# A change to a kernel

A Trainium2 kernel in raw Bass. Each change is traced through the code before it is run; then its result is given, and at the end why.

## The inputs

From the reference program:

~~~python
D_MODEL = 1024
BATCH = 1
SEQ = 128
DEPTH = 1
DEC_BATCH = 1
DEC_SEQ = 512
PAST_LEN = 128
GRID_W = 64
H_ATT = 8
HEAD_DIM = 64
D_ATT = H_ATT * HEAD_DIM
D_HYENA = 512
D_MIX = D_ATT + D_HYENA
D_IN = 3 * D_ATT + 3 * D_HYENA
NA_ROWS = 8
NA_COLS = 16
Q_BLOCK = 128
SHORT_CONV = 3
FILTER_BANDS = 16
EMB_DIM = 1 + 2 * FILTER_BANDS
FILTER_FF = 64
DECAY_TARGET = 1e-2
FAST_DECAY_PCT = 0.3
SLOW_DECAY_PCT = 1.5
MIN_DECAY = math.log(DECAY_TARGET) / SLOW_DECAY_PCT
MAX_DECAY = math.log(DECAY_TARGET) / FAST_DECAY_PCT
N_GROUPS = 4
EXPERTS_PER_GROUP = 4
N_EXPERTS = N_GROUPS * EXPERTS_PER_GROUP
TOP_K = 2
D_EXPERT = 512
N_MOD = 6
EPS = 1e-6
NEG_INF = -1e30
kernel_name = "hybrid_na_hyena_hmoe_diffusion_step"
f32 = jnp.float32
~~~

The reference program's inputs, by name, type and shape:

~~~text
x_prompt: float32 [1, 128, 1024]
x_sample: float32 [1, 512, 1024]
cache_k: float32 [1, 1, 128, 8, 64]
cache_v: float32 [1, 1, 128, 8, 64]
c: float32 [1, 1024]
c_ctx: float32 [1024]
w_ada: float32 [1, 1024, 6144]
b_ada: float32 [1, 6144]
norm1_g: float32 [1, 1024]
w_in: float32 [1, 1024, 3072]
rpb: float32 [1, 8, 15, 31]
conv_w: float32 [1, 3, 1536]
conv_b: float32 [1, 1536]
filt_w1: float32 [1, 33, 64]
filt_b1: float32 [1, 64]
filt_w2: float32 [1, 64, 64]
filt_b2: float32 [1, 64]
filt_w3: float32 [1, 64, 1024]
filt_freq: float32 [1, 64]
hyena_skip: float32 [1, 512]
gnorm_att: float32 [1, 512]
gnorm_hyena: float32 [1, 512]
w_out: float32 [1, 1024, 1024]
norm2_g: float32 [1, 1024]
router_grp_w: float32 [1, 1024, 4]
router_grp_b: float32 [1, 4]
router_exp_w: float32 [1, 1024, 16]
router_exp_b: float32 [1, 16]
w_gate: float32 [1, 16, 1024, 512]
w_up: float32 [1, 16, 1024, 512]
w_down: float32 [1, 16, 512, 1024]
final_g: float32 [1024]
~~~

## The kernel

This version passes the check below. Parts that the changes do not touch are left out, as marked.

~~~python
import math
from contextlib import ExitStack
import numpy as np
import concourse.bass as bass
from concourse import mybir
F32 = mybir.dt.float32
F16 = mybir.dt.float16
F32R = mybir.dt.float32r
I32 = mybir.dt.int32
U32 = mybir.dt.uint32
ALU = mybir.AluOpType
ACT = mybir.ActivationFunctionType
AX = mybir.AxisListType.X
P = 128
D = 1024
KT = D // P
LAT, CTX = 512, 128
TOK = LAT + CTX
NT = TOK // P
CT = NT - 1
H, DH = 8, 64
CH = 512
CB = CH // P
GRID_W, NA_ROWS, NA_COLS = 64, 8, 16
ROWS = LAT // GRID_W
# ... lines 26 to 40 left out
WQ, WK, WV, WX0, WX1, WVH = range(6)
HY = [WVH, WX1, WX0]
# ... lines 43 to 47 left out
PAIRS = H // 2
def heads(v):
    return 2 * v, 2 * v + 1
STEPS = PAIRS * NT + 9
# ... lines 52 to 55 left out
        21: [("wa", 4, 0)], 22: [("wa", 4, 1)]}
ROUTE_BEHIND_VALUES = {PAIRS * NT: 2}
ROUTER_STEP = 9
LOGITS_AT = {13: 0, 17: 1, 21: 2}
# ... lines 60 to 65 stand in the diff
        return []
    return (FILL[v - 1] if v == LATE_STEP + 1 else []) + FILL.get(v, [])
def stat_of(v):
    return v // PAIRS - 1 if v > PAIRS and v % PAIRS == 2 and v // PAIRS <= NT else None
PHASES = (2, 0, 3, 1)
def psum_jobs():
    jobs = []
    turn = [0, 0]
    def add(name, eng, bank=None):
        if bank is None:
            bank = turn[0] % 6
            turn[0] += 1
        jobs.append((name, bank, eng))
    def add_route(b):
        for g in range(2):
            add(("xrT", b, g), "act", 5 + turn[1] % 2)
# ... lines 82 to 105 left out
    for c in range(3):
        for cb in range(CB):
# ... lines 108 to 110 left out
        if c == 0:
# ... lines 112 to 114 left out
            for pair in range(2):
                add(("hyp", c, pair), "act")
    for t in range(NT):
        add(("zT", t), "act")
    for ri in range(2):
        add(("ufp", ri), "dve")
    for ri in range(2):
# ... lines 122 to 146 stand in the diff
            add(("rsh",), "dve", 7)
        for f in FILL.get(v, ()):
            if f[0] == "h2":
                add_route(f[1])
            else:
                add(f, "dve", 5 + turn[1] % 2)
                turn[1] += 1
        if 1 <= v <= PAIRS * NT and v % PAIRS == 0:
            add(("o", v // PAIRS - 1), "dve", 4)
# ... lines 156 to 168 left out
        if 0 <= v < PAIRS * NT:
# ... lines 170 to 179 left out
for _name, _bank, _eng in JOBS:
    if _name not in LATER.values():
        while _name is not None:
            ORD[_name] = 1 + sum(1 for n in ORD if JOBS[JOB[n]][2] == _eng)
# ... lines 184 to 191 stand in the diff
NCH = len(CHUNKS)
CHUNK = {c: i for i, c in enumerate(CHUNKS)}
ARRIVED = [16 * IN_SLOT[:i + 1].count(IN_SLOT[i]) for i in range(NCH)]
# ... lines 195 to 203 stand in the diff
TABLES = FORWARD + 2 * 2 * 2 * HALF
FRONT = 3 * P
def last_jobs():
    out = []
    for c in CHUNKS:
        if c[0] == "ada":
            out.append(("ada", c[1]) if c[2] == ADA_PARTS - 1 else None)
        elif c[0] == "tables":
            out.append(("inv", CB - 1))
        elif c[0] == "wout":
            out.append(("wa", NT - 1, c[1]))
        elif c[1] in HY:
            out.append(("hyp", HY.index(c[1]), 1))
        else:
            out.append({WQ: ("qp", 1), WK: ("kp", 1), WV: ("V", NT - 1)}[c[1]])
    return out
LAST_JOB = last_jobs()
def program(nc, a, outs):
    ctx = ExitStack()
    with ctx:
# ... lines 224 to 251 left out
        def at(kb, *shape):
            n = int(np.prod(shape))
            v = big[:, int(kb * KB):int(kb * KB) + n]
            if len(shape) == 1:
                return v
            names = "abcd"[:len(shape)]
            return v.rearrange(f"p ({' '.join(names)}) -> p {' '.join(names)}",
                               **{x: s for x, s in zip(names[1:], shape[1:])})
# ... lines 260 to 265 left out
        mw3 = at(137.75, 2, CH)
        mh = [at(141.75, TOK), at(144.25, TOK)]
        K, Kp = at(147, 2, 2, 2, CH), at(163, 2, CH)
        kodd = [at(129.5, 2, CH), at(178, 2, CH)]
        mtmp = [at(167, TOK), at(169.5, TOK)]
        xn = at(178, NT, D)
        UW = 644
# ... lines 273 to 276 left out
        zt = at(178, NT, CH)
        SD = at(0, 2, 2, 2, CH)
        uodd = [at(135, 2, CH), at(139, 2, CH)]
        ytmp = at(178, 2, 2, CH)
# ... lines 281 to 287 stand in the diff
        base = at(147, H, NA_ROWS, 3 * NA_COLS)
        Tm = at(159, 3, 512)
        pr = at(0, 4, 512)
# ... lines 291 to 296 left out
        gt1 = at(178, 2, D)
# ... lines 298 to 301 left out
        xrT, last_xrT = at(12, KT, P), at(0, KT, P)
# ... lines 303 to 315 left out
        g2row = at(196, 512)
        ckT = sb("ckT", [P, CB, P])
        craw = at(102, CH)
        cv = at(165, CH)
# ... lines 320 to 338 left out
        pair = sb("pair", [P, 2, 5, NT], F16)
# ... lines 340 to 350 left out
        ss = sb("ss", [P, 8, NT])
# ... lines 352 to 384 left out
        in_mlp, in_w3, iota_ok, dec_ok, in_cond, in_small, in_x, in_base, in_ctx = (
            sem(n) for n in ("in_mlp", "in_w3", "channel_numbers_ok", "decay_ok", "in_cond", "in_small", "in_x", "in_base", "in_ctx"))
# ... lines 387 to 390 left out
        m_out = [sem("m_row_out1"), sem("m_row_out2")]
        ada_used, scond_ok = sem("ada_chunk_used"), sem("scond_cleared")
        w3n_ok = sem("w3_negated")
        gt1_in, g2_in, sh2_in, tail_in = sem("gt1_in"), sem("g2_in"), sem("sh2_in"), sem("tail_in")
# ... lines 395 to 401 left out
        y_ok = sem("y_ok")
        hyo_ok, hsq_ok, hg_ok = sem("hyo_ok"), sem("hsq_ok"), sem("hyena_gained")
        hrt = sem("h_root")
        kv_out = sem("kv_out")
# ... lines 406 to 415 left out
        epsb = sb("epsb", [P, 1])
        turns = sb("frequency_in_turns", [P, 1])
        att_ok = sem("att_ok")
        hy_rt, x1_ok = sem("hyena_root"), sem("last_x1_ok")
# ... lines 420 to 439 left out
        g2row_in, pn_ok = sem("g2row_in"), sem("probs_normed")
# ... lines 441 to 449 left out
        def full(eng, *name):
            eng.wait_ge(pe_full, JOB[name] + 1)
            return bank[JOBS[JOB[name]][1]]
        def have(eng, *name):
            eng.wait_ge(drained[JOBS[JOB[name]][2]], ORD[name])
        def drain(ins, *name):
            return ins.then_inc(drained[JOBS[JOB[name]][2]], 1)
# ... lines 457 to 459 left out
        def win_high(act, c, r):
            i = PROJ[c][1]
            act.wait_ge(chunk_in[IN_SLOT[i]], ARRIVED[i])
            act.copy(WP[c][r][:, :], slot[IN_SLOT[i]][:, r * QW:(r + 1) * QW]).then_inc(wp_high, 1)
# ... lines 464 to 498 left out
        def turned_half(eng, copy, b, g):
# ... lines 500 to 502 left out
            drain(copy(turned_to(b)[:, 4 * g:4 * g + 4, :].rearrange("p a b -> p (a b)"), bk[:, :]), "xrT", b, g)
# ... lines 504 to 520 left out
        def _(sp):
# ... lines 522 to 539 left out
            for kt in range(2):
                sp.dma_start(K[:, kt, 0].rearrange("p b n -> p (b n)"),
                             a["dft"][:, TABLES + kt * 2 * CH:TABLES + (kt + 1) * 2 * CH]).then_inc(in_fwd, 16)
            load_chunk(2)
            load_chunk(3)
# ... lines 545 to 551 stand in the diff
            sp.dma_start(y_dram.rearrange("(p a) (b n) -> p (a b) n", p=P, n=P),
                         zeros.unsqueeze(1).broadcast_to([P, 2 * TOK * D // P // P, P])).then_inc(table_zero, 16)
            sp.wait_ge(m_out[1], 64)
            for c in range(2):
# ... lines 556 to 589 left out
            sp.wait_ge(p_ok, PAIRS * NT * 2)
# ... lines 591 to 638 left out
            def store_tiles(again):
                for t in range(NT):
                    sp.wait_ge(f_ok, again * NT + t + 1)
                    sp.dma_start(outs["y"][t * P:(t + 1) * P, :], yab[:, t, 1, :]).then_inc(f_out, 16)
# ... lines 643 to 657 left out
            sp.wait_ge(kv_out, 32)
        @block.gpsimd
        def _(pool):
# ... lines 661 to 690 left out
            def rows_of(dst, c, v, s_in):
                pool.dma_start(dst, m_dram[c:c + 1, v * D:(v + 1) * D].rearrange("a n -> (a n)")
                               .partition_broadcast(P)).then_inc(s_in, 16)
            def bias(u):
# ... lines 695 to 712 left out
                cols = slice(n * 512, (n + 1) * 512)
                pool.tensor_tensor(x[:, b, cols], x[:, b, cols], wtmp[:, (ADDED[f] - 1) % 2, :], ALU.add).then_inc(wt2_ok, 1)
            def store_h2(b):
                pool.wait_ge(h2_ok, 2 * b + 2)
# ... lines 717 to 729 stand in the diff
                        rows_of(SH2[c], c, 3, sh2_in)
                for f in FILL.get(v - 1, ()):
                    if f[0] != "h2" and ADDED[f] <= len(SUMS) - 2:
                        add_up(f)
                for u in heads(v + 2) if v >= 0 else (3,):
                    if u < CT * H:
                        bias(u)
                if v % PAIRS == 3 and 0 <= v // PAIRS - 2 < NT - 1:
                    store_h2(v // PAIRS - 2)
# ... lines 739 to 786 left out
        def _(act):
# ... lines 788 to 793 left out
            act.dma_start(craw, a["ck"]).then_inc(in_ctx, 16)
# ... lines 795 to 797 left out
            def load_bias(g):
                act.dma_start(b_buf[g], a["b_ada"][g]).then_inc(b_in[g], 16)
# ... lines 800 to 803 left out
            for layer in range(2):
                n = (FF, P)[layer]
                for i, (lo, hi) in enumerate(((0, LAT), (LAT, TOK))):
                    act.wait_ge(sin_arg, 2 * layer + i + 1)
                    act.activation(mh[layer][0:n, lo:hi], mtmp[0][0:n, lo:hi], ACT.Sin, scale=TURN).then_inc(sin_ok, 1)
                if layer == 0:
                    b = full(act, "ckT")
                    drain(act.copy(ckT[:, :, :].rearrange("p a b -> p (a b)"), b[:, :]), "ckT")
            act.wait_ge(iota_ok, 1)
            act.wait_ge(in_mlp, 16)
            for t in range(NT):
                act.activation(dec[:, t, :], dec[:, NT - 1, :], ACT.Exp, scale=decay[:, 0, t:t + 1],
                               bias=decay[:, 1, t:t + 1]).then_inc(dec_ok, 1)
# ... lines 817 to 821 left out
            act.activation(ss[:, 1, :], ss[:, 0, :], ACT.Sqrt, bias=epsb[:, :]).then_inc(x_rt, 1)
            act.wait_ge(x_rs, 1)
            for t in range(NT):
                act.activation(xn[:, t, :], x[:, t, :], ACT.Copy, scale=ss[:, 2, t:t + 1]).then_inc(xn_ok, 1)
            def odd_half(kt, ri):
                b = full(act, "kf", kt, ri, 1)
                drain(act.copy(kodd[kt][:, ri, :], b[:, :]), "kf", kt, ri, 1)
# ... lines 829 to 832 left out
            for k in range(1, KT, 2):
                b = full(act, "xT", k)
                drain(act.activation(hT[:, k, 0:LAT], b[:, :], ACT.Identity, scale=mcol[:, 0, k, 0:1],
                                     bias=mcol[:, 1, k, 0:1]), "xT", k)
# ... lines 837 to 839 left out
            for j in range(4):
                k = 4 + j
                ins = act.activation(hT[:, k, LAT:TOK], b[:, j * P:(j + 1) * P], ACT.Identity, scale=mcol[:, 0, k, 1:2],
                                     bias=mcol[:, 1, k, 1:2])
            drain(ins, "xTp", 1)
            for k in range(KT):
                have(act, "xT", k)
                act.copy(hTh[:, k, 0:LAT], hT[:, k, 0:LAT]).then_inc(hTh_ok, 1)
# ... lines 848 to 851 left out
            act.copy(hTh[:, :, LAT:TOK], hT[:, :, LAT:TOK]).then_inc(hTh_ok, 1)
            odd_half(0, 1)
            for ri in range(2):
                b = full(act, "kfp", ri)
                drain(act.copy(Kp[:, ri, :], b[:, :]), "kfp", ri)
            def conv_input(c, cb):
# ... lines 858 to 862 left out
                dst = ustrip[:, cb, 1:1 + LAT].rearrange("p (r b c) -> p b r c", r=ROWS, c=NA_COLS)
                drain(act.copy(dst[:, 0:CT - 1], b[:, 0:FRONT].rearrange("p (b r c) -> p b r c", r=ROWS, c=NA_COLS)), "hy", c, cb)
# ... lines 865 to 868 left out
            def conv_rest(c, pair):
                two = slice(2 * pair, 2 * pair + 2)
                b = full(act, "hyp", c, pair)[:, :].rearrange("p (a n) -> p a n", a=2)
                dst = ustrip[:, two, 1:1 + LAT].rearrange("p a (r b c) -> p b a r c", r=ROWS, c=NA_COLS)
                act.copy(dst[:, CT - 1], b[:, :, 0:P].rearrange("p a (r c) -> p a r c", c=NA_COLS))
                drain(act.copy(ustrip[:, two, LAT + 2:LAT + 2 + CTX], b[:, :, P:P + CTX]), "hyp", c, pair)
                have(act, "hyp", c, pair)
                for d in range(2 * pair, 2 * pair + 2):
                    dst = (z[:, d], ctmp[:, d % 2], x0[:, d])[c][:, 0:UW - 3]
                    if c == 1 and d >= 2:
                        act.wait_ge(z_ok, d - 1)
                    act.activation(dst, ustrip[:, d, 1:UW - 2], ACT.Identity, scale=cwb[:, HYROW[c], d, 1:2],
                                   bias=cwb[:, HYROW[c], d, 3:4]).then_inc(tap_ok, 1)
# ... lines 882 to 892 left out
            for t in range(NT):
                b = full(act, "zT", t)
                drain(act.copy(zt[:, t, :], b[:, :]), "zT", t)
            for r in range(2, 4):
                win_high(act, 3, r)
            for ri in range(2):
                for r in (2, 3):
                    b = full(act, "uf", ri, r)
                    drain(act.copy(uodd[ri][:, r - 2, :], b[:, :]), "uf", ri, r)
            def store_rows(g):
                for q in range(4):
                    n = (4 * g + q) * 512
                    act.dma_start(m_dram[:, n:n + 512], mrow[g][q * QUAD:q * QUAD + 2, :]).then_inc(m_out[g - 1], 16)
            full(act, "uf", 1, 1)
            load_bias(1)
            have(act, "uf", 1, 1)
            def hyena_gain():
                act.wait_ge(hyo_ok, CB)
                for cb in range(CB):
                    act.activation(sq[:, cb, :], hyoT[:, cb, :], ACT.Square).then_inc(hsq_ok, 1)
                act.wait_ge(hsq_ok, CB)
# ... lines 914 to 949 stand in the diff
                b, h = u // H, u % H
                n = P * (1 + len(key_tiles(b)))
                have(act, "s", u)
                if u >= 4:
                    full(act, "pt", u - 4)
                act.activation(pr[:, u % 4, 0:n], sc[:, u % 4, 0:n], ACT.Exp, bias=nmx[:, u % 4:u % 4 + 1], scale=-1.0,
                               accum_out=rsum[:, u % 4:u % 4 + 1]).then_inc(p_ok, 1)
            def probs_turned(u):
                nk = 1 + len(key_tiles(u // H))
# ... lines 959 to 961 left out
                drain(act.copy(PT[:, u % 2, 0:nk, :].rearrange("p a b -> p (a b)"), b[:, 0:nk * P]), "pt", u)
# ... lines 963 to 965 left out
            def x1_square(b):
                act.wait_ge(wt2_ok, ADDED[("wa", b, 1)])
                act.activation(sq_out, x[:, b, :], ACT.Square, scale=1.0 / 32.0,
                               accum_out=ss[:, 0, b:b + 1]).then_inc(x1_sq, 1)
            def last_x1_square(half, dst, done):
# ... lines 971 to 982 stand in the diff
                        att_squares(b)
                    if 0 <= b - 1 < NT - 1:
                        x1_square(b - 1)
                    elif b - 1 == NT - 1:
                        last_x1_square(0, ss[:, 7, 0:1], x1_half)
                        turned_half(act, act.copy, NT - 1, 0)
                        turned_half(act, act.copy, NT - 2, 0)
                        last_x1_square(1, ss[:, 0, NT - 1:NT], x1_sq)
                        turned_half(act, act.copy, NT - 1, 1)
                if v > PAIRS and v % PAIRS == 2 and b == NT:
                    act.wait_ge(x1_half, 2)
                    act.wait_ge(x1_sq, NT)
                    act.activation(ss[:, 1, NT - 1:NT], ss[:, 0, NT - 1:NT], ACT.Sqrt, bias=ss[:, 7, 0:1]).then_inc(n_rt, 1)
                elif v > PAIRS and v % PAIRS == 2 and 0 <= b - 1 < NT:
                    act.wait_ge(x1_sq, b)
                    act.activation(ss[:, 1, b - 1:b], ss[:, 0, b - 1:b], ACT.Sqrt, bias=epsb[:, :]).then_inc(n_rt, 1)
# ... lines 999 to 1010 left out
            for b in (NT - 2, NT - 1):
                bk = full(act, "rp", b)
                drain(act.copy(rparts[:, b % 2, :], bk[:, 0:P]), "rp", b)
# ... lines 1014 to 1021 left out
            def high_parts(w, n, s, freed, count, quarters=range(4)):
# ... lines 1023 to 1028 left out
                for r in quarters:
# ... lines 1030 to 1036 left out
                    act.copy(WH[:, high_half(w, s), r, :], quarter(n, s, w, r)).then_inc(high_ok[w], 1)
            def rows_high(n):
                for g in range(2):
                    act.wait_ge(xgT_full, n * 2 + (g + 1))
                    act.copy(xgTh[:, 4 * g:4 * g + 4, :].rearrange("p a b -> p (a b)"), bank[g][:, :]).then_inc(xh_ok, 1)
            def results(n, s):
# ... lines 1043 to 1045 left out
                act.activation(yout[:, s, 512:1024], bank[6][:, :], ACT.Copy, scale=1.0 / W_SCALE).then_inc(y_cp, 1)
# ... lines 1047 to 1076 left out
            def hidden_high(n):
# ... lines 1078 to 1080 left out
                act.copy(turned_hidden(n)[0][:, :, :].rearrange("p a b -> p (a b)"), bank[4][:, :]).then_inc(hh_ok, 1)
            def kept_high(n, s):
                act.wait_ge(used[2], n * 4 + 4)
                for h in range(2):
                    act.activation(yH[s][:, h * 512:(h + 1) * 512], kept_bank(s, h), ACT.Copy, scale=1.0 / W_SCALE).then_inc(yH_ok, 1)
# ... lines 1086 to 1094 left out
            def roots(again):
                for t in range(NT):
                    act.wait_ge(x_final, again * NT + t + 1)
                    link(act.activation(sqd, yab[:, t, 1, :], ACT.Square, scale=1.0 / 32.0, accum_out=ss[:, 0, t:t + 1]))
                    act.activation(ss[:, 1, t:t + 1], ss[:, 0, t:t + 1], ACT.Sqrt, bias=epsb[:, :]).then_inc(f_rt, 1)
# ... lines 1100 to 1102 left out
            with act.If(v > 0):
                act.wait_ge(yL_ok, 2 * KEPT)
                act.wait_ge(f_sum, 2 * NT)
                for s in range(KEPT):
                    act.copy(yout[:, s, :], x[:, 0, :]).then_inc(y_cp, 1)
# ... lines 1108 to 1111 left out
        def _(dve):
# ... lines 1113 to 1117 left out
            dve.memset(epsb[:, :], EPS).then_inc(consts_ok, 1)
            dve.wait_ge(in_mlp, 16)
            def ada(g):
                dve.wait_ge(b_in[g], 16)
                b = full(dve, "ada", g)
                m = mrow[g]
                if g == 2:
                    dve.wait_ge(m_out[0], 64)
                drain(dve.tensor_tensor(m, b[:, :], b_buf[g], ALU.add), "ada", g)
                if g == 2:
                    dve.wait_ge(g2row_in, 16)
                    have(dve, "ada", g)
                    rows = slice(0, 2 * QUAD)
                    dve.scalar_tensor_tensor(out=m[rows], in0=m[rows], scalar=1.0, in1=g2row[rows], op0=ALU.add, op1=ALU.mult)\
                       .then_inc(g2_done, 1)
            link(dve.tensor_scalar(turns[:, :], mlp_c[:, 2:3], 1.0 / TWO_PI, None, ALU.mult))
            for layer in range(2):
                n = (FF, P)[layer]
                for i, (lo, hi) in enumerate(((0, LAT), (LAT, TOK))):
# ... lines 1137 to 1140 left out
                    drain(dve.tensor_scalar(v, b[0:n, 0:hi - lo], mlp_c[0:n, layer:layer + 1], turns[0:n, :],
# ... lines 1142 to 1152 left out
            for t in range(NT):
                dve.wait_ge(dec_ok, NT if t == NT - 1 else t + 1)
                for d, dst in enumerate((s_flt, d_flt)):
                    b = full(dve, "filt", t, d)
                    drain(dve.tensor_tensor(dst[:, t, :], b[:, :], dec[:, t, :], ALU.mult), "filt", t, d)
            dve.wait_ge(x_rt, 1)
            dve.reciprocal(ss[:, 2, :], ss[:, 1, :]).then_inc(x_rs, 1)
            def fold(kt, ri):
# ... lines 1161 to 1164 left out
                drain(dve.tensor_tensor(K[:, kt, 1, ri, :], b[:, :], odd, ALU.subtract), "kf", kt, ri, 0)
            def phase_pair(ri, r):
# ... lines 1167 to 1171 left out
                drain(ins, "uf", ri, r)
# ... lines 1173 to 1191 left out
            drain(ins, "mcol")
# ... lines 1193 to 1201 left out
            for k in range(0, KT, 2):
                b = full(dve, "xT", k)
                drain(dve.tensor_scalar(hT[:, k, 0:LAT], b[:, :], mcol[:, 0, k, 0:1], mcol[:, 1, k, 0:1],
# ... lines 1205 to 1211 left out
            drain(ins, "xTp", 0)
# ... lines 1213 to 1226 left out
            for c in range(3):
                for r in range(4 if c < 2 else 2):
                    win_low(dve, c + 1, r)
                for cb in range(CB):
                    n += 1
                    dst = (z[:, cb], ctmp[:, cb % 2], x0[:, cb])[c][:, 0:UW - 3]
# ... lines 1233 to 1239 left out
                    if c == 1:
                        dve.tensor_tensor(z[:, cb, 0:UW - 3], z[:, cb, 0:UW - 3], dst, ALU.mult).then_inc(z_ok, 1)
# ... lines 1242 to 1248 left out
            drain(dve.tensor_tensor(Kp[:, 1, :], re[:, :], Kp[:, 1, :], ALU.mult), "ufp", 0)
            drain(dve.tensor_tensor(Kp[:, 0, :], im[:, :], Kp[:, 0, :], ALU.mult), "ufp", 1)
            have(dve, "ufp", 1)
            link(dve.tensor_tensor(Kp[:, 1, :], Kp[:, 1, :], Kp[:, 0, :], ALU.add))
            dve.tensor_tensor(Kp[:, 0, :], p0, p1, ALU.subtract).then_inc(y_ok, 1)
# ... lines 1254 to 1257 left out
            for kt in range(2):
# ... lines 1259 to 1266 left out
                dve.tensor_tensor(K[:, kt, 1], SD[:, kt, 0], SD[:, kt, 1], ALU.subtract).then_inc(y_ok, 1)
                dve.wait_ge(y_ok, kt + 2)
# ... lines 1269 to 1272 left out
            for cb in range(CB):
                b = full(dve, "inv", cb)
                by_parity = "p (m a) -> p m a"
                drain(dve.scalar_tensor_tensor(out=t1[:, cb % 2, 0:LAT].rearrange(by_parity, a=2),
# ... lines 1277 to 1289 left out
            drain(ins, "invp")
            have(dve, "invp")
            for cb in range(CB):
                dve.tensor_tensor(hyoT[:, cb, LAT:TOK], t1[:, cb % 2, cb // 2 * P:cb // 2 * P + P],
                                  x0[:, cb, LAT + 1:LAT + 1 + CTX], ALU.mult).then_inc(hyo_ok, 1)
# ... lines 1295 to 1300 left out
            drain(dve.tensor_copy(ss[:, 5, :], b[:, 0:NT]), "hst")
            have(dve, "hst")
            dve.tensor_copy(rsh[:, 1, :], ss[:, 5, :]).then_inc(hrt, 1)
            ada(2)
            def scores(u):
# ... lines 1306 to 1313 left out
                drain(dve.tensor_tensor_reduce(sc[:, u % 4, 0:n], b[:, 0:n], Tm[:, u % 3, 0:n], 1.0, 3.0e38,
# ... lines 1315 to 1321 left out
            def out_tile(b):
# ... lines 1323 to 1326 left out
                drain(dve.tensor_copy(r.rearrange("p a n -> p (a n)"), bk[:, :]), "o", b)
                if b == 0:
                    dve.wait_ge(kv_out, 32)
# ... lines 1330 to 1338 left out
            def stat(b):
                bk = full(dve, "ast", b)
                drain(dve.tensor_copy(ss[:, 3, b:b + 1], bk[:, b:b + 1]), "ast", b)
# ... lines 1342 to 1358 left out
            def modulated_router():
# ... lines 1360 to 1365 left out
                drain(dve.tensor_copy(rshift[:, :], bk[0:2, 0:NG + NE]), "rsh")
# ... lines 1367 to 1376 left out
            def quarter_sums(b):
                bk = full(dve, "rp", b)
                drain(dve.tensor_copy(rparts[:, b % 2, :], bk[:, 0:P]), "rp", b)
            def logits(b):
                bk = full(dve, "rt", b)
                drain(dve.scalar_tensor_tensor(out=lg[:, b, :], in0=bk[:, 0:NG + NE], scalar=ss[:, 2, b:b + 1],
                                               in1=rbm[:, b // CT, :], op0=ALU.mult, op1=ALU.add), "rt", b)
            def weighted(f):
# ... lines 1385 to 1390 stand in the diff
                cols = slice(n * 512, (n + 1) * 512)
                drain(dve.scalar_tensor_tensor(out=w, in0=bk[:, :], scalar=rsh[:, 1 if kind == "wh" else 0, b:b + 1],
                                               in1=gt1[:, b // CT, cols], op0=ALU.mult, op1=ALU.mult), *f)
                if i > len(SUMS) - 2:
                    have(dve, *f)
                    dve.wait_ge(wt2_ok, len(SUMS) - 2)
# ... lines 1397 to 1403 stand in the diff
                    for u in heads(v + 1):
                        scores(u)
                b = v // PAIRS - 1
                if b == NT - 1 and v % PAIRS == 2:
# ... lines 1408 to 1415 left out
                if v + 1 < PAIRS * NT:
# ... lines 1417 to 1423 left out
                if v > PAIRS and v % PAIRS == 2 and 0 <= b - 1 < NT and b != NT - 1:
# ... lines 1425 to 1429 left out
                    else:
                        turned_half(dve, dve.tensor_copy, NT - 2, 1)
                        dve.wait_ge(x1_half, 1)
                        dve.tensor_tensor(ss[:, 7, 0:1], ss[:, 7, 0:1], epsb[:, :], ALU.add).then_inc(x1_half, 1)
# ... lines 1434 to 1478 left out
            drain(dve.scalar_tensor_tensor(out=rankm[:, :, :], in0=bk[:, 0:NT * NE].rearrange("p (t e) -> p t e", e=NE),
                                           scalar=1.0, in1=A[:, :, :], op0=ALU.add, op1=ALU.mult), "rank")
            have(dve, "rank")
            def slots_of(n, e, s, columns=4):
                wait_past(dve, idx_full, n - 1)
                dve.tensor_copy(pair[:, s, 1:1 + columns, :].unsqueeze(3), choice[:, 0:columns, :, bass.ds(e, 1)]).then_inc(dest_ok, 1)
# ... lines 1485 to 1576 left out
            def rest_of_routing():
# ... lines 1578 to 1597 left out
                drain(dve.tensor_reduce(most, bk[:, 0:NE], AX, ALU.max), "total")
# ... lines 1599 to 1605 left out
                for s in range(2):
                    dve.tensor_copy(pair[:, s, 2:5, :].unsqueeze(3), choice[:, 1:4, :, s:s + 1]).then_inc(parts_ok, 1)
# ... lines 1608 to 1672 left out
        def _(pe):
            def open_bank(*name):
                j = JOB[name]
                prev = [q for q in range(j) if JOBS[q][1] == JOBS[j][1]]
                if prev:
                    have(pe, *JOBS[prev[-1]][0])
                return bank[JOBS[j][1]]
            def close(ins):
                ins.then_inc(pe_full, 1)
# ... lines 1682 to 1689 left out
            def turn(out, src):
                return pe.transpose(out, src, ident[:, :])
            pe.wait_ge(consts_ok, 2)
            def ada(g, part):
                W = chunk(("ada", g, part)).rearrange("p (k n) -> p k n", n=AW)
                b = open_bank("ada", g) if part == 0 else bank[7]
                for k in range(2):
                    for q in range(4):
                        rows = slice(q * QUAD, (q + 1) * QUAD)
                        ins = pe.matmul(b[rows, :], scond[:, 2 * part + k, :], W[:, k, q * 512:(q + 1) * 512],
                                        start=part + k == 0, stop=part == ADA_PARTS - 1 and k == 1)
                if part == ADA_PARTS - 1:
                    close(ins)
                else:
                    ins.then_inc(ada_used, 1)
            pe.wait_ge(in_mlp, 16)
            for layer in range(2):
# ... lines 1707 to 1713 left out
                if layer == 0:
                    pe.wait_ge(in_ctx, 16)
# ... lines 1716 to 1763 left out
            for g in range(2):
# ... lines 1765 to 1768 left out
                close(ins)
# ... lines 1770 to 1776 left out
            def split_group(out, terms, c=None):
                for k, (l, r) in enumerate(terms):
                    if c is not None and k % 2 == 0:
                        pe.wait_ge(wp_low, 4 * c + k // 2 + 1)
                    ins = products(out, l, r, k == 0, k == len(terms) - 1)
                return ins
            def win_parts(c, k, lo, hi):
                cols = slice(k % 2 * 512 + lo, k % 2 * 512 + hi)
# ... lines 1785 to 1802 stand in the diff
                    if k % 2 == 0:
                        pe.wait_ge(wp_low, k // 2 + 1)
                    pe.wait_ge(hTl_ok, k + 1)
                    for cb in range(CB):
                        ins = products(banks[cb][:, 0:FRONT], win_parts(0, k, cb * P, (cb + 1) * P), input_parts(k, 0, FRONT),
                                       k == 0, k == KT - 1)
                        if k == KT - 1:
                            close(ins)
                for ri in range(2):
                    filter_spectrum(1, ri)
                pe.wait_ge(hTl_ok, KT + 1)
                rest = TOK - FRONT
                for cb in range(CB):
                    bp = open_bank("hyp", 0, cb // 2)
                    ins = split_group(bp[:, cb % 2 * rest:(cb % 2 + 1) * rest],
                                      [(win_parts(0, k, cb * P, (cb + 1) * P), input_parts(k, FRONT, TOK)) for k in range(KT)])
# ... lines 1819 to 1835 left out
            tables = chunk(("tables",))
# ... lines 1837 to 1841 left out
            ada(1, 3)
            project(("q",), ("qp",), 3)
            pe.wait_ge(y_ok, 3)
            for cb in range(CB):
                b = open_bank("inv", cb)
# ... lines 1847 to 1850 left out
                close(ins)
            b = open_bank("invp")
            for cb in range(CB):
                ins = group(b[:, cb * P:(cb + 1) * P], [(Kp[:, ri, cb * P:(cb + 1) * P], dftp[:, 2 + ri, :])
# ... lines 1855 to 1883 stand in the diff
                    kc = ckT[hp:hp + DH, pair, :] if b < CT else KTt[hp:hp + DH, pair, LAT:TOK]
                    ins = pe.matmul(bk[:, 0:P], QT[hp:hp + DH, pair, b * P:(b + 1) * P], kc, start=True, stop=True)
                    if not kts:
                        close(ins)
                if kts:
                    for u in heads(v):
                        hp = u % 2 * DH
                        bk = bank[JOBS[JOB[("s", u)]][1]]
                        close(pe.matmul(bk[:, P:P * (1 + len(kts))], QT[hp:hp + DH, pair, b * P:(b + 1) * P],
                                        KTt[hp:hp + DH, pair, kts[0] * P:(kts[-1] + 1) * P], start=True, stop=True))
            def turn_probs(u):
                bk = open_bank("pt", u)
                pe.wait_ge(pn_ok, u + 1)
                for j in range(1 + len(key_tiles(u // H))):
                    ins = turn(bk[:, j * P:(j + 1) * P], pr[:, u % 4, j * P:(j + 1) * P])
                close(ins)
            def values(v):
                b, pair = v // PAIRS, v % PAIRS
# ... lines 1902 to 1940 left out
            def logits(b):
# ... lines 1942 to 1944 left out
                close(pe.matmul(bk[:, 0:NG + NE], rparts[:, b % 2, :], fold4[:, :], start=True, stop=True))
# ... lines 1946 to 1949 left out
            def router_shift():
                pe.wait_ge(mcol2_in, 64)
                bk = open_bank("rsh")
                close(group(bk[0:2, 0:NG + NE], [(mcol2[:, 1, k, :], rw[:, k, :]) for k in range(KT)]))
            def mixed(f):
                kind, b, n = f
                W = chunk(("wout", n)).rearrange("p (k n) -> p k n", n=512)
                src, k0 = (attT, 0) if kind == "wa" else (hyoT, CB)
                if kind == "wa":
                    pe.wait_ge(att_ok, b + 1)
                bk = open_bank(*f)
# ... lines 1961 to 1969 stand in the diff
                    router_shift()
                for f in FILL.get(v, ()):
                    if f[0] == "h2":
# ... lines 1973 to 1975 left out
                if 1 <= v <= PAIRS * NT:
# ... lines 1977 to 2001 left out
            def numbers(n, s, columns=5):
# ... lines 2003 to 2008 left out
                group(bank[7][:, c], [(sel[:, s, t, :], pair[:, s, c, t]) for t in range(NT)]).then_inc(idx_full, 1)
# ... lines 2010 to 2149 left out
def kernel(**inp):
# ... lines 2151 to 2193 left out
    outs = {n: nc.dram_tensor("out_" + n, s, F32, kind="ExternalOutput").ap() for n, s in shapes.items()}
# ... lines 2195 to 2200 left out
~~~

## The check

Each version is built for the chip and then run in the instruction-level simulator with its race detector on. The run must end, and the outputs must be finite and agree with the reference within bounds. A version can fail by a data race, a semaphore race, a deadlock, NaN or inf, wrong values, a read of memory that it has not written, or a refusal by the build. The simulator fills memory that was never written with NaN and refuses most reads of bytes that still belong to an earlier tile.

## Change 1, to the kernel above

~~~diff
--- before.py
+++ after.py
@@ -60,6 +60,8 @@
 ROUTE_LAST_STEP = PAIRS * NT + 2
 SUMS = [f for v in range(STEPS) for f in FILL.get(v, ()) if f[0] != "h2"]
 LATE_STEP = PAIRS * NT + 1
+KEYS_IN = {-1: (0, 1), 0: (2,), 1: (3,)}
+NEW_KEYS_STEP = 1
 ADDED = {f: i + 1 for i, f in enumerate(SUMS)}
 def fillers_out(v):
     if v == LATE_STEP:
@@ -122,25 +124,27 @@
         for r in PHASES:
             add(("uf", ri, r), "act" if r >= 2 else "dve")
     add(("ada", 1), "dve", 7)
-    for c in "qk":
-        for cb in range(CB):
-            add((c, cb), "act")
-            if cb % 2:
-                add((c + "p", cb // 2), "act")
-        if c == "q":
-            for cb in range(CB):
-                add(("inv", cb), "dve")
-            add(("invp",), "dve")
-        else:
-            add(("hst",), "dve")
+    for cb in range(CB):
+        add(("q", cb), "act")
+        if cb % 2:
+            add(("qp", cb // 2), "act")
+    for cb in range(CB):
+        add(("inv", cb), "dve")
+    add(("invp",), "dve")
     for t in range(NT):
         add(("V", t), "act")
     add(("ada", 2), "dve", 7)
-    add(("nk",), "act")
+    add(("hst",), "dve")
     for v in range(-1, STEPS):
+        for cb in KEYS_IN.get(v, ()):
+            add(("k", cb), "act", 4 + cb % 2)
+            if cb % 2:
+                add(("kp", cb // 2), "act", 6)
         if v + 1 < PAIRS * NT:
             for u in heads(v + 1):
                 add(("s", u), "dve", u % 2)
+        if v == NEW_KEYS_STEP:
+            add(("nk",), "act", 6)
         if stat_of(v) is not None:
             add(("ast", stat_of(v)), "dve", 7)
         if v == ROUTER_STEP:
@@ -184,8 +188,8 @@
             _name = LATER.get(_name)
 LOADS = [(("ada", 0, 0), 0), (("ada", 0, 1), 1), (("ada", 0, 2), 2), (("ada", 0, 3), 3), (("win", WVH), 0),
          (("win", WX1), 1), (("win", WX0), 2), (("ada", 1, 0), 3), (("ada", 1, 1), 3), (("ada", 1, 2), 0),
-         (("win", WQ), 1), (("tables",), 3), (("ada", 1, 3), 2), (("win", WK), 2), (("ada", 2, 0), 1), (("win", WV), 1),
-         (("ada", 2, 1), 3), (("ada", 2, 2), 2), (("ada", 2, 3), 3), (("wout", 0), 1), (("wout", 1), 2)]
+         (("win", WQ), 1), (("tables",), 3), (("ada", 1, 3), 2), (("win", WV), 2), (("ada", 2, 0), 1), (("ada", 2, 1), 3),
+         (("win", WK), 1), (("ada", 2, 2), 3), (("ada", 2, 3), 3), (("wout", 0), 2), (("wout", 1), 1)]
 CHUNKS = [c for c, _ in LOADS]
 IN_SLOT = [s for _, s in LOADS]
 NRING = 4
@@ -195,9 +199,9 @@
 EARLY_HALF = {"up0": 1, "gate1": 0, "gate2": None}
 ESLOTS = 6
 ESLOT = [1, 2, 0, 3, 4, 5]
-PROJ = [(w, CHUNK[("win", w)]) for w in HY + [WQ, WK, WV]]
+PROJ = [(w, CHUNK[("win", w)]) for w in HY + [WQ, WV, WK]]
 WIN_KB = [[167, 171, 133.5, 125], [182, 186, 190, 194], [167, 171, 140, 178],
-          [188, 192, 167, 171], [178, 182, 188, 192], [0, 4, 8, 12]]
+          [188, 192, 167, 171], [0, 4, 8, 12], [178, 182, 188, 192]]
 HYROW = range(3)
 HALF = LAT // 2
 FORWARD = 2 * 4 * P
@@ -281,7 +285,7 @@
         yptmp = [at(175, CH), at(145, CH)]
         hyoT = at(104, CB, TOK)
         sq = at(167, CB, TOK)
-        t1 = at(0, 2, TOK)
+        t1 = at(178, 2, TOK)
         QT, KTt = at(134.75, CB, TOK), at(124.5, CB, TOK)
         V = at(114.25, NT, CH)
         nkb = at(188, CH)
@@ -545,7 +549,7 @@
             sp.dma_start(dftp[:, :, :], a["dftp"]).then_inc(in_dft, 16)
             for i in range(4, NCH - 1):
                 load_chunk(i)
-            full(sp, "V", NT - 1)
+            full(sp, "kp", 1)
             sp.dma_start(x, a["x"].rearrange("(t p) n -> p t n", p=P)).then_inc(in_x, 16)
             load_chunk(NCH - 1)
             sp.wait_ge(zeros_ok, 1)
@@ -717,13 +721,12 @@
                 pool.dma_start(h2_dram[b * P:(b + 1) * P, :], h2[:, b % 2, :]).then_inc(h2_out[b % 2], 16)
             for u in range(3):
                 bias(u)
-            have(pool, "kp", 1)
-            pool.wait_ge(m_out[0], 64)
-            for c in range(2):
-                rows_of(gt1[:, c, :], c, 2, gt1_in)
             for v in range(-1, STEPS):
                 if v == 1:
-                    have(pool, "V", NT - 1)
+                    have(pool, "kp", 1)
+                    pool.wait_ge(m_out[0], 64)
+                    for c in range(2):
+                        rows_of(gt1[:, c, :], c, 2, gt1_in)
                     pool.wait_ge(m_out[1], 64)
                     for c in range(2):
                         rows_of(G2[:, c, :], c, 4, g2_in)
@@ -914,36 +917,34 @@
                 for cb in range(CB):
                     act.activation(hyoT[:, cb, :], hyoT[:, cb, :], ACT.Copy, scale=chn[:, 1, cb:cb + 1]).then_inc(hg_ok, 1)
             act.wait_ge(sets_ok, 1)
-            for ch, dst, scale in (("q", QT, -DH ** -0.5), ("k", KTt, 1.0)):
-                for cb in range(CB):
-                    b = full(act, ch, cb)
-                    drain(act.activation(dst[:, cb, 0:FRONT], b[:, 0:FRONT], ACT.Copy, scale=scale), ch, cb)
-                    if ch == "k":
-                        win_high(act, 5, cb)
-                    if cb % 2 == 0:
-                        continue
+            def turned_out(ch, dst, scale, cb):
+                b = full(act, ch, cb)
+                drain(act.activation(dst[:, cb, 0:FRONT], b[:, 0:FRONT], ACT.Copy, scale=scale), ch, cb)
+                if cb % 2:
                     b = full(act, ch + "p", cb // 2)
                     drain(act.activation(dst[:, cb - 1:cb + 1, FRONT:TOK], b[:, :].rearrange("p (a n) -> p a n", a=2), ACT.Copy,
                                          scale=scale), ch + "p", cb // 2)
-                if ch == "q":
-                    act.wait_ge(y_ok, 3)
-                    for r in range(4):
-                        win_high(act, 4, r)
-                    have(act, "ada", 1)
-                    store_rows(1)
-                    load_bias(2)
-                    act.dma_start(g2row, a["g2r"]).then_inc(g2row_in, 16)
-                    hyena_gain()
-                    have(act, "invp")
-                    act.dma_start(cv, a["cv"]).then_inc(in_ctx, 16)
+            for cb in range(CB):
+                turned_out("q", QT, -DH ** -0.5, cb)
+            act.wait_ge(y_ok, 3)
+            for r in range(4):
+                win_high(act, 4, r)
+            have(act, "ada", 1)
+            store_rows(1)
+            load_bias(2)
+            act.dma_start(g2row, a["g2r"]).then_inc(g2row_in, 16)
+            hyena_gain()
+            have(act, "invp")
+            act.dma_start(cv, a["cv"]).then_inc(in_ctx, 16)
             for t in range(NT):
                 b = full(act, "V", t)
                 drain(act.copy(V[:, t, :], b[:, :]), "V", t)
-            b = full(act, "nk")
-            drain(act.copy(nkb, b[:, :]), "nk")
-            have(act, "nk")
+                if t < 4:
+                    win_high(act, 5, t)
+            have(act, "V", NT - 1)
             act.dma_start(outs["v"], V[:, CT, :]).then_inc(kv_out, 16)
-            act.dma_start(outs["k"], nkb).then_inc(kv_out, 16)
+            act.wait_ge(hrt, 1)
+            act.activation(ss[:, 6, :], ss[:, 5, :], ACT.Sqrt, scale=1.0 / CH, bias=epsb[:, :]).then_inc(hy_rt, 1)
             act.wait_ge(g2_done, 1)
             store_rows(2)
             def exps(u):
@@ -971,12 +972,17 @@
                 act.wait_ge(x1_ok, half + 1)
                 act.activation(sq_out[:, half * 512:(half + 1) * 512], x[:, NT - 1, half * 512:(half + 1) * 512], ACT.Square,
                                scale=1.0 / 32.0, accum_out=dst).then_inc(done, 1)
-            act.wait_ge(hrt, 1)
-            act.activation(ss[:, 6, :], ss[:, 5, :], ACT.Sqrt, scale=1.0 / CH, bias=epsb[:, :]).then_inc(hy_rt, 1)
             for v in range(-1, STEPS):
+                for cb in KEYS_IN.get(v, ()):
+                    turned_out("k", KTt, 1.0, cb)
                 if v + 1 < PAIRS * NT:
                     for u in heads(v + 1):
                         exps(u)
+                if v == NEW_KEYS_STEP:
+                    bk = full(act, "nk")
+                    drain(act.copy(nkb, bk[:, :]), "nk")
+                    have(act, "nk")
+                    act.dma_start(outs["k"], nkb).then_inc(kv_out, 16)
                 b = v // PAIRS - 1
                 if v > PAIRS and v % PAIRS == 1:
                     if b < NT:
@@ -1385,6 +1391,8 @@
                 kind, b, n = f
                 i = ADDED[f]
                 bk = full(dve, *f)
+                if i == 1:
+                    dve.wait_ge(gt1_in, 32)
                 if i > 2:
                     dve.wait_ge(wt2_ok, i - 2)
                 w = wtmp[:, (i - 1) % 2, :]
@@ -1397,7 +1405,6 @@
                     dve.tensor_tensor(x[:, b, cols], x[:, b, cols], w, ALU.add).then_inc(x1_ok, 1)
             dve.wait_ge(hy_rt, 1)
             link(dve.reciprocal(rsh[:, 1, :], ss[:, 6, :]))
-            dve.wait_ge(gt1_in, 32)
             dve.wait_ge(in_small, 80)
             for v in range(-1, STEPS):
                 if v + 1 < PAIRS * NT:
@@ -1785,18 +1792,20 @@
                 return WP[c][k // 2][:, cols], WL[IN_SLOT[PROJ[c][1]]][:, k // 2, cols]
             def input_parts(k, lo, hi):
                 return hTh[:, k, lo:hi], hTl[:, k, lo:hi]
+            def project_block(job, jobp, c, cb):
+                rest = TOK - FRONT
+                weights = [win_parts(c, k, cb * P, (cb + 1) * P) for k in range(KT)]
+                b = open_bank(*job, cb)
+                close(split_group(b[:, 0:FRONT], [(weights[k], input_parts(k, 0, FRONT)) for k in range(KT)],
+                                  c if cb == 0 else None))
+                bp = open_bank(*jobp, cb // 2)
+                ins = split_group(bp[:, cb % 2 * rest:(cb % 2 + 1) * rest],
+                                  [(weights[k], input_parts(k, FRONT, TOK)) for k in range(KT)])
+                if cb % 2:
+                    close(ins)
             def project(job, jobp, c):
-                rest = TOK - FRONT
                 for cb in range(CB):
-                    weights = [win_parts(c, k, cb * P, (cb + 1) * P) for k in range(KT)]
-                    b = open_bank(*job, cb)
-                    close(split_group(b[:, 0:FRONT], [(weights[k], input_parts(k, 0, FRONT)) for k in range(KT)],
-                                      c if cb == 0 else None))
-                    bp = open_bank(*jobp, cb // 2)
-                    ins = split_group(bp[:, cb % 2 * rest:(cb % 2 + 1) * rest],
-                                      [(weights[k], input_parts(k, FRONT, TOK)) for k in range(KT)])
-                    if cb % 2:
-                        close(ins)
+                    project_block(job, jobp, c, cb)
             def project_first():
                 banks = [open_bank("hy", 0, cb) for cb in range(CB)]
                 for k in range(KT):
@@ -1855,29 +1864,32 @@
                                                         for ri in range(2)])
             close(ins)
             ada(2, 0)
-            project(("k",), ("kp",), 4)
             ada(2, 1)
+            for t in range(NT):
+                b = open_bank("V", t)
+                close(split_group(b[:, :], [(input_parts(k, t * P, (t + 1) * P), win_parts(4, k, 0, 512))
+                                            for k in range(KT)], 4 if t == 0 else None))
+                if t == 1:
+                    ada(2, 2)
+            ada(2, 3)
             b = open_bank("hst")
             pe.wait_ge(hsum_ok, 1)
             for t in range(NT):
                 ins = pe.matmul(b[:, t:t + 1], sq[:, 0, t * P:(t + 1) * P], ones[:, 0:1], start=True, stop=True)
             close(ins)
-            for t in range(NT):
-                b = open_bank("V", t)
-                close(split_group(b[:, :], [(input_parts(k, t * P, (t + 1) * P), win_parts(5, k, 0, 512))
-                                            for k in range(KT)], 5 if t == 0 else None))
-            ada(2, 2)
-            ada(2, 3)
-            have(pe, "kp", 1)
-            b = open_bank("nk")
-            for cb in range(CB):
-                ins = turn(b[:, cb * P:(cb + 1) * P], KTt[:, cb, LAT:TOK])
-            close(ins)
-            have(pe, "V", NT - 1)
-            pe.wait_ge(in_ctx, 32)
+            def new_keys():
+                have(pe, "kp", 1)
+                b = open_bank("nk")
+                for cb in range(CB):
+                    ins = turn(b[:, cb * P:(cb + 1) * P], KTt[:, cb, LAT:TOK])
+                close(ins)
             def scores(v):
                 b, pair = v // PAIRS, v % PAIRS
                 kts = key_tiles(b)
+                if b == 0:
+                    have(pe, "k", pair)
+                elif v == PAIRS:
+                    have(pe, "kp", 1)
                 for u in heads(v):
                     hp = u % 2 * DH
                     bk = open_bank("s", u)
@@ -1961,9 +1973,14 @@
                 close(group(bk[:, :], [(src[:, cb, b * P:(b + 1) * P], W[:, k0 + cb, :]) for cb in range(CB)]))
             pe.wait_ge(hg_ok, CB)
             pe.wait_ge(in_small, 80)
+            pe.wait_ge(in_ctx, 32)
             for v in range(-1, STEPS):
+                for cb in KEYS_IN.get(v, ()):
+                    project_block(("k",), ("kp",), 5, cb)
                 if v + 1 < PAIRS * NT:
                     scores(v + 1)
+                if v == NEW_KEYS_STEP:
+                    new_keys()
                 if stat_of(v) is not None:
                     att_stat(stat_of(v))
                 if v == ROUTER_STEP:
~~~

### Trace

1. Hunks in order.
- Constants: `KEYS_IN` and `NEW_KEYS_STEP` are new names, steps -1, 0 and 1.
- `psum_jobs`: the k and kp jobs move into the step loop (banks 4, 5, 6). V follows invp. `("ada", 2)` now precedes `("hst",)`. nk takes bank 6 at step 1.
- `LOADS`: WV to slot 2, WK to slot 1, ada 2 parts 0–3 to slots 1, 3, 3, 3, wout 0 to slot 2, wout 1 to slot 1.
- `PROJ` and `WIN_KB`: index 4 is WV at 0–16 KiB, index 5 is WK at 178, 182, 188, 192.
- `t1` moves from 0 to 178.
- Sync queue: the load of x waits for kp 1 instead of the last V.
- Pool: the gt1 load moves to v == 1, after kp 1.
- ScalarE: `turned_out`, V before the keys, `hy_rt` moved up, nk inside the loop.
- VectorE: the `gt1_in` wait moves into `weighted`, at the first filler.
- TensorE: `project_block`, V before the keys, ada parts 2 and 3 before hst, `new_keys`, waits in `scores`, `in_ctx` moved down.

2. TensorE close order against JOBS. `full` waits for `pe_full` to reach `JOB + 1`, so closes must follow JOBS. The code gives q/qp, inv, invp, V 0–5 or fewer (NT = 5, so V 0–4), ada 2 closed by `ada(2, 3)`, then hst. JOBS now lists V, `("ada", 2)`, `("hst",)`. These agree. In the loop at v = -1: k 0, k 1, kp 0, then s 0 and s 1. At v = 0: k 2, s 2, s 3. At v = 1: k 3, kp 1, s 4, s 5, nk. The code projects, scores, then calls `new_keys`, so the order holds.

3. Bank 6 across steps. `project_block(..., 2)` at v = 0 opens kp 1, whose JOBS place is at v = 1. Would an earlier JOBS entry on bank 6 that TensorE issues later make it wait on itself? kp 0 is the earlier entry shown, and ScalarE drains it at v = -1. Fillers use `5 + turn[1] % 2`. The earliest `FILL` entries are left out, so whether one falls at v = 0 cannot be settled.

4. Start flags in kp 1. cb 2 fills columns 0–255 and completes; cb 3 begins columns 256–511 with start set, which clears the bank's bits and not its data, as the PSUM page of the Trainium skill states. The finished columns survive.

5. ScalarE drains against ORD. Order in code: q/qp, V 0–4, then k 0, k 1, kp 0 at v = -1, k 2 at v = 0, k 3, kp 1, nk at v = 1. JOBS gives the same sequence among these; the pt positions are partly left out. No mismatch is visible.

6. VectorE drains against ORD. `drain` adds one to `drained["dve"]`, and `have` waits for `ORD[name]`, a rank built by walking JOBS: `ORD[_name] = 1 + sum(1 for n in ORD if JOBS[JOB[n]][2] == _eng)`. Does VectorE still drain in that rank order now that ada 2 and hst are swapped? Its code is outside every hunk: `drain(dve.tensor_copy(ss[:, 5, :], b[:, 0:NT]), "hst")`, `have(dve, "hst")`, `dve.tensor_copy(rsh[:, 1, :], ss[:, 5, :]).then_inc(hrt, 1)`, then `ada(2)`.

7. Numbers. Let invp have rank n. The V, k and kp jobs belong to ScalarE and do not count. Before the change hst was n + 1 and ada 2 was n + 2. After the change ada 2 is n + 1 and hst is n + 2. VectorE reaches hst with the counter at n. Its `full` passes, since TensorE closes both jobs. The copy drains, giving n + 1. `have(dve, "hst")` asks for n + 2. The only increment left to supply it is the drain inside `ada(2)`, which stands behind this wait in the same in-order queue. VectorE stops for ever.

8. Could something correct the rank? The walk skips names in `LATER.values()` and ranks them after their key. The definition of `LATER` is left out and untouched. An entry hst → ada 2 would restore the old ranks, but the old JOBS already had hst before ada 2 with no VectorE job between, so nothing in the printed code required one. On the printed lines the cycle stands.

9. Followers. ScalarE's `act.wait_ge(hrt, 1)` never passes, since `hrt` is raised after the stuck wait. `hy_rt` is then never raised, the step loop's exps never run, and TensorE stalls once scores banks go undrained.

10. `t1` at 178: 2 × 640 × 4 bytes = 5 KiB, 178–183. WK's first high part overwrites 178–182 in the V loop, after `hyena_gain` (`hyo_ok` at CB) and `have(act, "invp")`. The CTX multiplies that read `t1` raise `hyo_ok`; the LAT ones are left out, so whether CB covers the last read is not shown. WV's high parts go to 0–16, where SD lay, behind `y_ok` 3, raised after SD's last subtraction.

11. gt1 at 178–186 shares WK's bytes. Pool's `have(pool, "kp", 1)` comes after TensorE's last WK product, and `weighted` waits for `gt1_in` at i == 1, with later fillers behind it on the same queue. Pool's bias for u = 4, 5 is issued at v = 0, before that wait, so scores(2) does not depend on the blocked part.

12. Keys: `have(pe, "k", pair)` guards block 0, and kp 1 is awaited at v == PAIRS before the rest columns are read. Context keys for b < CT come from `ckT`; the v load is awaited by `in_ctx` 32 before the loop. These reads are covered.

13. Weighing. The certain failure on printed lines is VectorE's own wait for hst at a rank that counts the not yet issued ada 2 drain; it is met before the attention loop and on every schedule. The unseen filler bank and `hyo_ok` count are only possible faults. The forecast is a deadlock, with the unseen `LATER` the main way out.

Verdict before the run: it deadlocks (chance of passing: 10 in 100).

### Result

The version deadlocked.

~~~text
DeadlockException: Deadlock detected!
simulate(): machine quiescent with 13 timeline(s) still parked — deadlock:
  Core 0: DVE waits for an instruction of its own.
  The program has branches, so an instruction said to be still to come may never run.
  Core 0: DVE is stuck at I-2999 (TensorCopy, kernel.py:1309): dve_bank_drained (Sem106) is 38 and must be >= 39. DVE I-3003 (TensorTensor, kernel.py:1132) would add 1, but comes 2 instructions after this wait, on the same engine; 82 more instructions would add to it.
  Core 0: SP is stuck at I-99 (DMACopy, kernel.py:553): pe_bank_full (Sem104) is 92 and must be >= 101. PE I-6447 (Matmult, kernel.py:1904) would add 1, but comes 3 instructions after I-64
~~~

## Trying a fix

Step 7 found it: DVE's `have(dve, "hst")` needs 39 and sees 38 at line 1309, while line 1132, the drain in `ada(2)`, stands behind it. VectorE must drain `("ada", 2)` first, matching the changed JOBS and TensorE's close order.

~~~diff
--- before.py
+++ after.py
@@ -1305,8 +1305,8 @@
                 win_low(dve, 5, r)
             b = full(dve, "hst")
+            ada(2)
             drain(dve.tensor_copy(ss[:, 5, :], b[:, 0:NT]), "hst")
             have(dve, "hst")
             dve.tensor_copy(rsh[:, 1, :], ss[:, 5, :]).then_inc(hrt, 1)
-            ada(2)
             def scores(u):
                 b = full(dve, "s", u)
~~~

`ada(2)` now raises the count to 38 and the hst copy to 39. Its waits rest on `load_bias(2)`, `store_rows(1)` and the g2row load, all issued by ScalarE before it waits for `hrt`, so no new cycle appears. The deadlock hid the step loop beyond TensorE's first key projections: a filler on bank 6 at step 0 and the moved loads of x and gt1 remain unproved, which keeps the odds moderate. Chance of passing: 62 in 100.

The patched version passed the check.

The run confirms that the hst wait now passes and that the places left open in the forecast, the possible step 0 filler among them, pass in the simulator; the patched version was not run on a chip. The patch cures the fault and keeps the change. It gives up raising `hrt` before the waits of `ada(2)`. Those also include `full(dve, "ada", g)`, TensorE's close, which the forecast's list leaves out. Restoring the old order both in JOBS and in TensorE's closes would be another place.

## Why change 1 failed

The deciding rule comes from the code: `have` waits for `ORD[name]`, a rank counted over JOBS (names in `LATER` apart), so VectorE must drain its banks in the order of those ranks. The same VectorE lines stand in the passing kernel, protected there by JOBS listing hst first.

A chip would hang too: the wait and its increment sit in one queue, and the Trainium skill states that VectorE's queue is strict FIFO.

The trace in hindsight. Step 7 decided it; its n is 37.

Two side statements are false. Step 7, "The only increment left to supply it": the message counts 82 more besides I-3003; the drain of ada 2 is merely the next one.

Step 9, "TensorE stalls once scores banks go undrained": it stops earlier. `scores(0)` runs `have(pe, "k", pair)`, and ScalarE, held at `hrt`, never drains k 0.

The result settles step 8: the missing `LATER` lines do not restore the old rank, since 39 is demanded. Steps 3 and 10 rested on left-out lines; the patched version keeps those places and passes the simulator, which says nothing of a chip.

To carry over. When a job list that fixes semaphore ranks is reordered, check the drain order of every engine that uses those ranks, not only the order in which TensorE closes the banks. An engine that waits for its own drains deadlocks if the rank asked for is higher than the number of drains it issues before that wait.
